# A change to a kernel

A Trainium2 kernel in raw Bass. Each change is traced through the code before it is run; then its result is given, and at the end why.

## The inputs

From the reference program:

~~~python
D_MODEL = 1024
BATCH = 1
SEQ = 256
DEPTH = 2
D_MIX = D_MODEL
D_GROUP = D_MIX // 4
HEAD_DIM = 64
RET_HEADS = D_GROUP // HEAD_DIM
ML_HEADS = D_GROUP // HEAD_DIM
CHUNK = 128
S5_CH = 16
S5_GROUPS = D_GROUP // S5_CH
S5_STATE = 64
HY_ORDER = 2
HY_EMB = 33
HY_BANDS = (HY_EMB - 1) // 2
HY_FFN = 64
HY_FAST_DECAY = 0.3
HY_SLOW_DECAY = 1.5
HY_TARGET = 1e-2
SHORT_CONV = 3
D_FF = 2816
N_EXPERTS = 8
TOP_K = 2
D_FF_EXPERT = 3584
ROPE_BASE = 10000.0
EPS = 1e-5
DN_ALPHA = (2 * DEPTH) ** 0.25
DN_BETA = (8 * DEPTH) ** -0.25
N_DENSE = (DEPTH + 1) // 2
N_MOE = DEPTH // 2
RET_COLS = 4 * D_GROUP
S5_COLS = D_GROUP
HY_COLS = (HY_ORDER + 1) * D_GROUP
ML_COLS = 4 * D_GROUP + 4 * ML_HEADS
D_IN = RET_COLS + S5_COLS + HY_COLS + ML_COLS
kernel_name = "hybrid_parallel_heads_encoder"
~~~

The reference program's inputs, by name, type and shape:

~~~text
x: float32 [1, 256, 1024]
ln_in_w: float32 [1024]
ln_in_b: float32 [1024]
w_in: float32 [2, 1024, 3088]
w_out: float32 [2, 1024, 1024]
ret_gn_w: float32 [2, 256]
s5_a_re: float32 [2, 2, 16, 64]
s5_a_im: float32 [2, 2, 16, 64]
s5_log_dt: float32 [2, 2, 16]
s5_b_re: float32 [2, 16, 64, 16]
s5_b_im: float32 [2, 16, 64, 16]
s5_c_re: float32 [2, 2, 16, 16, 64]
s5_c_im: float32 [2, 2, 16, 16, 64]
s5_d: float32 [2, 256]
s5_w_glu: float32 [2, 256, 256]
hy_conv_w: float32 [2, 3, 768]
hy_conv_b: float32 [2, 768]
hy_w1: float32 [2, 33, 64]
hy_b1: float32 [2, 64]
hy_w2: float32 [2, 64, 64]
hy_b2: float32 [2, 64]
hy_w3: float32 [2, 64, 1024]
hy_freq: float32 [2, 64]
hy_bias: float32 [2, 2, 256]
ml_conv_w: float32 [2, 3, 512]
ml_conv_b: float32 [2, 512]
ml_gate_b: float32 [2, 4, 4]
ml_gn_w: float32 [2, 256]
ln1_w: float32 [2, 1024]
ln1_b: float32 [2, 1024]
ln2_w: float32 [2, 1024]
ln2_b: float32 [2, 1024]
ffn_w1: float32 [1, 1024, 2816]
ffn_w3: float32 [1, 1024, 2816]
ffn_w2: float32 [1, 2816, 1024]
moe_router: float32 [1, 1024, 8]
moe_w1: float32 [1, 8, 1024, 3584]
moe_w3: float32 [1, 8, 1024, 3584]
moe_w2: float32 [1, 8, 3584, 1024]
~~~

## The kernel

This version passes the check below. Parts that the changes do not touch are left out, as marked.

~~~python
import math
from contextlib import ExitStack
import numpy as np
import concourse.bass as bass
from concourse import mybir
F32 = mybir.dt.float32
F32R = mybir.dt.float32r
I32 = mybir.dt.int32
ALU = mybir.AluOpType
ACT = mybir.ActivationFunctionType
AX = mybir.AxisListType
P = 128
D = 1024
L = 256
TT = L // P
KT = D // P
DEPTH = 2
DG = 256
# ... lines 19 to 24 left out
NE = 8
EPS = 1e-5
ALPHA = (2 * DEPTH) ** 0.25
FC = 256
NC_FF = D_FF // FC
NC_E = D_FFE // FC
SLOTS = 4
SLOT = 3 * KT * FC
MIX = KT * 512
CH = NE * NC_E
HS = KT // 2
UPW = 2 * KT * FC
# ... lines 37 to 41 left out
POS = {u: p for p, u in enumerate(UNITS)}
UNIT_BANK = (5, 6, 5, 6, 5, 6, 5, 6, 5, 6, 5, 1, 2)
VW = H * (HD + 1)
VO = VW + DG
WIN_LOADS = ((0, (0, 3)), (1, (8, 9)), (2, (10, 11)), (1, (1, 2)), (2, (6, 7)), (0, (4, 5)))
# ... lines 47 to 52 stand in the diff
NEG = -1.0e30
def columns(sizes):
    at, out = 0, {}
# ... lines 56 to 72 stand in the diff
        place_of = {}
# ... lines 74 to 79 stand in the diff
        def bc(ap, axis, n):
            shape = list(ap.shape)
            shape.insert(axis, n)
            return ap.unsqueeze(axis).broadcast_to(shape)
        ring = [sb(f"ring{i}", [P, SLOT]) for i in range(SLOTS)]
        h = sb("h", [P, TT, D])
        lnb = sb("lnb", [P, 2 * D])
        cst = sb("cst", [P, CONST_W])
# ... lines 88 to 94 stand in the diff
        spec = sb("spec", [P, 2, TT, 512])
        sc = sb("sc", [P, 2048])
        small = sb("small", [P, 360])
        over = sb("over", [P, 8], I32)
        def over_sb(name, under, first, shape):
            return nc.alloc_sbuf_tensor_at(name, shape, F32R, offset=place_of[under] + 4 * first)
        xs = f"ring{SPLIT_SLOT}"
        ff_x = [over_sb("ff_x_hi", "hT", 0, [P, KT, L]), over_sb("ff_x_lo", xs, 0, [P, KT, L])]
        ff_up = [over_sb(f"ff_up_{n}", xs, (1 + i) * KT * L, [P, 2, KT, P]) for i, n in enumerate(("hi", "lo"))]
        ff_w2 = [over_sb(f"ff_w2_{n}", "lnb", i * D, [P, D]) for i, n in enumerate(("hi", "lo"))]
        ff_mid = [over_sb(f"ff_mid_{n}", "sc", 1024 + i * 512, [P, 2, L]) for i, n in enumerate(("hi", "lo"))]
        ex_w2_hi = [over_sb(f"ex_w2_hi{i}", a, 0, [P, 2 * D]) for i, a in enumerate(("spec", "hT"))]
        ex_mid = [over_sb("ex_mid_hi", "cv", 2048, [P, 2, L]), over_sb("ex_mid_lo", "uT", 0, [P, 2, L])]
        assert UPW <= CONST["rot_c"][0] and 2 * KT * P <= PAR["gate_w"][0]
        ex_up_hi = over_sb("ex_up_hi", "cst", 0, [P, KT, 2 * FC])
        assert all(place_of[f"ring{i}"] == place_of["ring0"] + 4 * i * SLOT for i in range(SLOTS))
        win = [nc.alloc_sbuf_tensor_at(f"win{i}", [P, MIX], F32, offset=place_of["ring0"] + 4 * i * MIX)
               for i in range(3)]
        ring_lo = [over_sb(f"ring_lo{i}", f"ring{i}", 0, [P, SLOT]) for i in range(SLOTS)]
        ex_x = [[over_sb(f"ex_x{i}_{n}", a, q * KT * P, [P, KT, P]) for q, n in enumerate(("hi", "lo"))]
                for i, a in enumerate(("cv", "pr", "lnb"))]
        assert 3 * D <= PAR["gate_w"][0]
        y_hi, y_lo = over_sb("y_hi", "yT", 0, [P, D]), over_sb("y_lo", "pr", 2 * D, [P, D])
        assert CONST["pick"][0] == CONST["pos"][0] + 2 * L and H * P == 512
        h_hi = [over_sb("h_hi0", "yT", D, [P, D]), over_sb("h_hi1", "cst", CONST["pos"][0], [P, D])]
        h_lo = over_sb("h_lo", "h", 0, [P, TT, D])
        pick_x = over_sb("pick_x", "sc", 1024, [P, TT, 2 * P])
        place = [over_sb(f"place{i}", "sc", 1536 + i * 256, [P, L]) for i in range(2)]
        bank = [ctx.enter_context(nc.psum_tensor(f"bank{i}", [P, 512], F32)) for i in range(8)]
        def K(name, rows=P):
            a, b = CONST[name]
            return cst[0:rows, a:b]
# ... lines 127 to 129 left out
        ident = K("ident")
        decay = K("decay").rearrange("p (h j) -> p h j", h=H)
        dft = [K(n).rearrange("p (t f) -> p t f", t=TT) for n in ("dft_c", "dft_s")]
        idft = [K(n).rearrange("p (t f) -> p t f", t=TT) for n in ("idft_c", "idft_s")]
        window = K("window").rearrange("p (t c) -> p t c", t=TT)
        rot = [K(n).rearrange("p (t c) -> p t c", t=TT) for n in ("rot_c", "rot_s")]
        z_feat = cst[64:97, CONST["pick"][0]:CONST["pick"][0] + L]
        w1_feat = pr[64:97, PAR["hy_w12"][0]:PAR["hy_w12"][1]]
# ... lines 138 to 144 stand in the diff
        rtmp = lnf[:, 1024:1536]
        cen = lnf[:, 0:512]
        sqr = lnf[:, 512:1024]
        ytm = [a.rearrange("p (t c) -> p t c", t=TT) for a in (sc[:, 0:512], lnf[:, 1024:1536])]
        st = sc[:, 512:1536].rearrange("p (b m n) -> p b m n", b=2, m=2)
        ztm = sc[:, 0:512].rearrange("p (t c) -> p t c", t=TT)
# ... lines 151 to 160 left out
        onerow = K("ones", H)[:, 0:1].broadcast_to([H, L])
        wmask = cvf[:, 0:1024].rearrange("p (q d b n) -> p q d b n", q=2, d=2, b=2)
        wml = sc[:, 256:1792].rearrange("p (q b n) -> p q b n", q=2, b=6)
# ... lines 164 to 184 left out
        s5c = W("s5_c").rearrange("p (r j c) -> p r j c", r=2, c=32)
        s5b = W("s5_b").rearrange("p (t r m) -> p t r m", t=2, r=2)
# ... lines 187 to 198 left out
        rt = [vo[:, 16 * i:16 * i + 16].rearrange("p (t e) -> p t e", t=2) for i in range(8)]
        posx = vo[:, 128:160].rearrange("p (t e) -> p t e", t=2)
        comb = vo[:, 160:192].rearrange("p (t e) -> p t e", t=2)
        cmp1 = vo[:, 192:320].rearrange("p (t a b) -> p t a b", t=2, a=8)
        cmp2 = vo[:, 320:448].rearrange("p (t a b) -> p t a b", t=2, a=8)
# ... lines 204 to 209 stand in the diff
        s_pos = sem("positions_in")
        win_in = [sem(f"win{i}_loaded") for i in range(3)]
        loaded = [sem(f"ffn_slot{i}_loaded") for i in range(SLOTS)]
        freed = sem("ffn_chunk_split")
# ... lines 214 to 216 left out
        ln_var, ln_rstd, h_ready, ht_ps, ht_ready = (
            sem("ln_var"), sem("ln_rstd"), sem("h_ready"), sem("ht_transposed"), sem("ht_ready"))
        mix_ready = sem("residual_psum")
# ... lines 220 to 251 left out
        q_res = sem("residual_scaled")
        q_lg, q_l, q_ex, q_sel, q_pos, q_px = (
            sem("router_logits"), sem("router_centred"), sem("router_exp"), sem("router_selected"),
            sem("router_pos_psum"), sem("router_done"))
        e_pr, e_mt, e_mh, e_wh, e_wl, e_uh, e_ul, e_uu, e_xh = (
            sem("ex_mid_f32"), sem("ex_mid_transposed"), sem("ex_mid_hi"), sem("ex_w2_hi"), sem("ex_w2_split"),
            sem("ex_up_hi_ready"), sem("ex_up_split"), sem("ex_up_used"), sem("ex_x_hi"))
        e_p, e_g, e_xg, e_tm, e_t, e_sil, e_mid, e_dn, e_y, e_sc, e_acc = (
            sem("ex_onehot"), sem("ex_gather_psum"), sem("ex_x"), sem("ex_place_psum"), sem("ex_place"),
# ... lines 261 to 267 stand in the diff
        def ff_use(i):
            return FF_SLOTS[i % 3], 16 * (i // 3 + 1)
        def win_use(l, j):
            b = (WIN_LOADS[j] if j < 6 else WOUT_LOADS[j - 6])[0]
            order = [w[0] for w in WIN_LOADS] + [w[0] for w in WOUT_LOADS]
            return b, 16 * (l * order.count(b) + order[:j + 1].count(b))
# ... lines 274 to 292 left out
        def _(sp):
            def load_ff(i):
                s, _ = ff_use(i)
# ... lines 296 to 298 left out
            def load_win(l, j):
                b, _ = win_use(l, j)
                if j >= 3:
                    before = WIN_LOADS[{3: 1, 4: 2, 5: 0}[j]] if j < 6 else WIN_LOADS[j - 3]
                    sp.wait_ge(pj, 13 * l + POS[before[1][1]] + 1)
# ... lines 304 to 328 left out
            sp.dma_start(cst[:, first.stop:CONST_W], const[:, first.stop:CONST_W]).then_inc(s_pos, 16)
# ... lines 330 to 343 left out
            sp.wait_ge(mix_ready, 2)
# ... lines 345 to 369 left out
            sp.wait_ge(mix_ready, 4)
            for c in range(2, 4):
                load_first(c)
            def load_chunk(g):
                sp.wait_ge(e_uu, 2 * (g + 1 - SLOTS))
                load_up(g, moe[g % CH])
                if g > SLOTS:
                    sp.wait_ge(e_dn, g + (2 - SLOTS))
                    load_w2(g - 1, moe[(g - 1) % CH])
            def load_last_w2(g):
                sp.wait_ge(e_dn, g + (2 - SLOTS))
                load_w2(g - 1, moe[(g - 1) % CH])
# ... lines 382 to 388 stand in the diff
                load_up(CH, moe[0])
                for g in range(CH + 1, 2 * CH):
                    load_chunk(g)
                load_last_w2(2 * CH)
                sp.wait_ge(e_uu, 2 * NC_E * (2 * NE - 1))
# ... lines 394 to 400 left out
        def _(po):
            nc.gpsimd.memset(mhalf, -0.5).then_inc(init, 1)
            po.wait_ge(init, 1)
            for n in range(NLN):
                if n in (1, 3):
                    l = n // 2
                    if l:
                        po.wait_ge(f_sum, 2)
# ... lines 409 to 411 left out
                    for i in range(8):
                        po.wait_ge(b_x, 2 * (8 * l + i + 1))
                        T = s5_table(i)
                        nc.gpsimd.tensor_tensor(T, T, s5_work[2 + i % 2], ALU.add).then_inc(b_sum, 1)
                    for m in range(2):
                        k = n - 1 + m
                        po.wait_ge(n_var, k + 1)
                        nc.gpsimd.tensor_tensor(hrstd, hvar, mhalf, ALU.pow).then_inc(n_rstd, 1)
                for i, t in enumerate(TILES[n]):
# ... lines 421 to 431 stand in the diff
                            k = 4 * j + q
                            ins = tr(bank[HT_BANK[n] + 2 * t + j][:, q * P:(q + 1) * P], h[:, t, k * P:(k + 1) * P],
# ... lines 434 to 442 stand in the diff
                if k == 0:
                    pe.wait_ge(s_par, 16 * (l + 1))
                    pe.wait_ge(s_pos, 16)
                    mm(pb[0][0:64, 0:L], w1_feat, z_feat, start=True, stop=True).then_inc(f_mm, 1)
                elif k == 1:
                    pe.wait_ge(f_sin, 2 * l + 1)
                    mm(pb[1][0:64, 0:L], W("hy_w12", 64), fx[3], start=True, stop=True).then_inc(f_mm, 1)
                elif k < 6:
# ... lines 451 to 456 left out
                    mm(pb[j % 2][:, :], fx[3][:, (j // 2) * P:(j // 2 + 1) * P],
                       W("hy_w3", 64)[:, (j % 2) * 512:(j % 2 + 1) * 512], start=True, stop=True).then_inc(f_raw, 1)
# ... lines 459 to 478 left out
            def unit(l, i):
                p = POS[i]
                b = bank[UNIT_BANK[p]]
                before = [q for q in range(p) if UNIT_BANK[q] == UNIT_BANK[p]]
# ... lines 483 to 669 left out
            def out_product(l, group, b):
# ... lines 671 to 676 left out
                t, hf = b // 2, b % 2
# ... lines 678 to 692 left out
                if done[(l, b)] + done.get((l, b ^ 1), 0) == 8:
                    ins.then_inc(mix_ready, 1)
            def mix_0():
                pe.wait_ge(ht_ready, 4)
# ... lines 697 to 782 left out
            def mix_1():
                pe.wait_ge(ht_ready, 12)
# ... lines 785 to 859 left out
            def dense():
                NU = 2 * NC_FF
                def up(u):
                    for w in range(2):
                        pe.wait_ge(d_ul, 2 * u + w + 1)
                        for k in range(KT):
                            for n, (i, j) in enumerate(SPLIT):
                                ins = mm(bank[4 + u % 2][:, w * L:(w + 1) * L], ff_up[j][:, w, k, :],
                                         ff_x[i][:, k, :], start=(k == 0 and n == 0), stop=(k == KT - 1 and n == 2))
                        ins.then_inc(d_up, 1)
                def down(u):
                    pe.wait_ge(d_mid, 2 * u + 2)
                    for t in range(TT):
                        for hf in range(2):
                            for n, (i, j) in enumerate(SPLIT):
                                ins = mm(bank[2 * t + hf][:, :], ff_mid[i][:, u % 2, t * P:(t + 1) * P],
                                         ff_w2[j][:, hf * 512:(hf + 1) * 512], start=False,
                                         stop=(u == NU - 1 and n == 2))
                        if u == NU - 1 and t == 0:
                            ins.then_inc(d_half, 1)
# ... lines 880 to 885 left out
                    if u < len(PRE1):
                        pre(1, PRE1[u])
                down(NU - 1)
# ... lines 889 to 915 stand in the diff
                elif q >= 2:
                    pe.wait_ge(e_xg, 4 * m + q - 1)
                for i in range(2):
                    k = 2 * q + i
                    for t in range(TT):
                        for n, part in enumerate((h_hi[t], h_lo[:, t, :])):
                            ins = mm(bank[6 + q % 2][:, i * 2 * P:(i + 1) * 2 * P], part[:, k * P:(k + 1) * P],
                                     pick_x[:, t, :], start=(t == 0 and n == 0), stop=(t == 1 and n == 1))
                ins.then_inc(e_g, 1)
            def placing(x):
                pe.wait_ge(e_xg, 4 * (x // 2) + 3)
                if x % 2:
                    pe.wait_ge(e_acc, 4 * (x - 1))
                for t in range(TT):
                    one = pick_x[:, t, (x % 2) * P:(x % 2 + 1) * P]
                    ins = tr(bank[6][:, t * P:(t + 1) * P], one.bitcast(F32), ident)
                ins.then_inc(e_tm, 1)
            def scatter(x, q0):
                if q0 == 0:
                    pe.wait_ge(e_yl, x * 2 + 2)
                    last = x % NE == NE - 1
                    pe.wait_ge(e_t, x + 1 if last else x + 2)
                for q in (q0, q0 + 1):
                    if q >= 2:
                        pe.wait_ge(e_acc, x * 4 + (q - 1))
                    for n, part in enumerate((y_hi, y_lo)):
                        ins = mm(bank[6 + q % 2][:, :], place[x % 2][:, (q // 2) * P:(q // 2 + 1) * P],
                                 part[:, (q % 2) * 512:(q % 2 + 1) * 512], start=(n == 0), stop=(n == 1))
                    ins.then_inc(e_sc, 1)
            def up(g, carried):
                x, c = g // NC_E, g % NC_E
                b = bank[4 + g % 2]
# ... lines 948 to 956 stand in the diff
                            ins = mm(b[:, :], ex_x[x % 3][x_][:, k, :], (ex_up_hi, lo)[w_][:, k, :],
                                     start=(k == 0 and m == 0), stop=(k == KT - 1 and m == 2))
                    ins.then_inc(e_uu, 1)
            def mid_transposes(g):
                pe.wait_ge(e_pr, g + 1)
                for f in range(2):
                    ins = tr(bank[4 + g % 2][:, f * P:(f + 1) * P], mid[:, f * P:(f + 1) * P], ident)
                ins.then_inc(e_mt, 1)
            def down(g):
# ... lines 966 to 969 left out
                for hf in range(2):
                    for f in range(2):
                        o = f * D + hf * 512
                        w2 = (ex_w2_hi[g % 2][:, o:o + 512], lo[:, UPW + o:UPW + o + 512])
                        for m, (a, b) in enumerate(SPLIT):
                            ins = mm(bank[2 * (x % 2) + hf][:, :], ex_mid[a][:, g % 2, f * P:(f + 1) * P], w2[b],
                                     start=(c == 0 and f == 0 and m == 0),
                                     stop=(c == NC_E - 1 and f == 1 and m == 2))
                ins.then_inc(e_dn, 1)
            pe.sem_inc(e_dn, 2)
# ... lines 980 to 994 stand in the diff
                        if c == 7:
                            placing(x + 1)
                    elif x < x0 + NE - 1:
                        if c == 7:
                            pe.wait_ge(e_acc, 4 * x)
                        if 7 <= c < 11:
                            gather((x + 1) // 2, c - 7)
                        if c == 11:
                            placing(x + 1)
                mid_transposes(b * CH + CH - 1)
                down(b * CH + CH - 1)
# ... lines 1006 to 1020 stand in the diff
                            bank[HT_BANK[n] + 2 * t + j][:, :].rearrange("p (q n) -> p q n", q=4), ACT.Copy
                            ).then_inc(ht_ready, 1)
            def pre(l, k):
# ... lines 1024 to 1034 left out
                elif k == 11:
                    ac.wait_ge(s_par, 16 * (l + 1))
                    act(s5v[0], W("log_dt"), ACT.Exp).then_inc(c_dt, 1)
# ... lines 1038 to 1040 left out
                    act(s5v[6], s5v[3], ACT.Sin, scale=TURN).then_inc(c_exp, 1)
                    ac.wait_ge(ach, l + 1)
                    ac.wait_ge(s_pos, 16)
                    act(s5v[7], s5v[5], ACT.Sin, scale=-TURN, bias=K("halfpi")).then_inc(c_exp, 1)
                elif 13 <= k < 21:
# ... lines 1046 to 1055 left out
                    act(b[:, 1], tfr, ACT.Sin, scale=TURN).then_inc(t_tab, 1)
                    act(b[:, 0], tfr, ACT.Abs).then_inc(t_tab, 1)
                    ac.wait_ge(t_tab, 3 * v + 2)
                    act(b[:, 0], b[:, 0], ACT.Sin, scale=-TURN, bias=K("halfpi")).then_inc(t_tab, 1)
# ... lines 1060 to 1062 left out
            def take_unit(l, i):
                b = bank[UNIT_BANK[POS[i]]]
                ac.wait_ge(pj, 13 * l + POS[i] + 1)
                if i == 0:
                    act(uT[:, :, :], b[:, :].rearrange("p (t n) -> p t n", t=2), ACT.Copy).then_inc(u_ev, 1)
                elif i < 6:
                    for q in range(2):
                        t = 2 * (i - 1) + q
                        act(cv[:, t, :], b[:, q * L:(q + 1) * L], ACT.Identity,
                            scale=conv_w[:, t, 1:2], bias=conv_w[:, t, 3:4]).then_inc(cv_c, 1)
# ... lines 1073 to 1076 left out
                else:
                    t = i - 10
                    act(v65[:, t, :, 0:HD], b[:, 0:256].rearrange("p (a c) -> p a c", a=H), ACT.Copy)
                    act(vo_t[:, t, VW:VO], b[:, 256:512], ACT.Sigmoid).then_inc(vo_ev, 1)
# ... lines 1081 to 1084 left out
            def hyena(l, n):
                u = 2 * l + n
                ac.wait_ge(z_tr, u + 1)
                act(sc[:, 0:512], bank[0][:, :], ACT.Copy).then_inc(z_tm, 1)
# ... lines 1089 to 1094 left out
            def ret_qk(l):
                for half in range(2):
                    ac.wait_ge(r_tr, 2 * l + half + 1)
                    act(qkT[:, 2 * half:2 * half + 2, :], bank[4 + half][:, :].rearrange("p (q n) -> p q n", q=2),
                        ACT.Copy).then_inc(r_qk, 1)
            def ml_gates(l, j):
                ac.wait_ge(m_gt, 2 * l + j + 1)
                ac.wait_ge(b_y, 8 * l + 2)
                act(g4[:, 2 * j:2 * j + 2, :], bank[4][0:H, :].rearrange("p (k n) -> p k n", k=2),
                    ACT.Copy).then_inc(m_g4, 1)
            def ml_log(l):
                ac.wait_ge(m_abs, l + 1)
                act(ex, ex, ACT.Exp, scale=-1.0).then_inc(m_exp, 1)
# ... lines 1108 to 1126 left out
            def s5_take_y(l):
                ac.wait_ge(b_y, 8 * (l + 1))
                act(ring[2][:, 0:512], bank[7][:, :], ACT.Copy).then_inc(b_ysb, 1)
# ... lines 1130 to 1178 left out
            def mix_1():
# ... lines 1180 to 1206 left out
                head_out(3, 4, W("ml_gn"), 6)
            def split_up(q, s):
                wt = ring[s][:, 0:UPW].rearrange("p (k n) -> p k n", k=KT)
                act(ex_up_hi[:, HS * q:HS * (q + 1), :], wt[:, HS * q:HS * (q + 1), :], ACT.Copy).then_inc(e_uh, 1)
            def ff_up_hi(u, w):
# ... lines 1212 to 1214 left out
                wt = ring[s][:, 0:2 * KT * FC].rearrange("p (k w n) -> p k w n", k=KT, w=2)
                act(ff_up[0][:, w], wt[:, :, w, (u % 2) * P:(u % 2 + 1) * P], ACT.Copy).then_inc(d_uh, 1)
            evacuate_h(0)
            for l in range(DEPTH):
# ... lines 1219 to 1222 left out
                if l == 1:
                    ac.wait_ge(mix_ready, 4)
                    ac.wait_ge(up_in[MOE_SLOTS[0]], 16)
                    for q in range(2):
# ... lines 1227 to 1232 stand in the diff
                if l == 0:
                    for u in range(2 * NC_FF):
                        if u < 2 * NC_FF - 1:
                            ac.wait_ge(d_up, 2 * u + 1)
# ... lines 1237 to 1243 left out
                        ac.wait_ge(d_pr, u + 1)
                        act(ff_mid[0][:, u % 2, :], mid, ACT.Copy).then_inc(d_mh, 1)
                        if u:
                            ac.wait_ge(d_dn, u)
# ... lines 1248 to 1256 stand in the diff
                ac.wait_ge(e_g, 4 * m + (q + 1))
                for i in range(2):
                    ins = act(ex_x[(2 * m + i) % 3][0][:, 2 * q:2 * q + 2, :],
                              bank[6 + q % 2][:, :].rearrange("p (k e s) -> p k e s", k=2, e=2)[:, :, i, :], ACT.Copy)
                ins.then_inc(e_xh, 1)
            def take_y(x):
                ac.wait_ge(e_dn, x * NC_E + NC_E + 2)
                for q in range(2):
                    act(y_hi[:, q * 512:(q + 1) * 512], bank[2 * (x % 2) + q][:, :], ACT.Copy).then_inc(e_y, 1)
            def mid_hi(g):
                ac.wait_ge(e_mt, g + 1)
                act(ex_mid[0][:, g % 2, :], bank[4 + g % 2][:, 0:L], ACT.Copy).then_inc(e_mh, 1)
            def all_experts(b):
                x0 = b * NE
                if b:
                    ac.wait_ge(up_in[MOE_SLOTS[CH % SLOTS]], 16 * (CH // SLOTS + 1))
                    ac.wait_ge(e_uu, 2 * CH)
                    for q in range(2):
                        split_up(q, MOE_SLOTS[CH % SLOTS])
                for q in range(4):
                    take_x(x0 // 2, q)
                for i in range(CH):
# ... lines 1279 to 1281 left out
                    more = i < CH - 1
                    if i:
                        mid_hi(g - 1)
                    if 8 <= c < 12 and x % 2 and x < x0 + NE - 1:
# ... lines 1286 to 1295 left out
                    ac.wait_ge(e_dn, g + 1)
                    act(ex_w2_hi[g % 2][:, :], ring[here][:, UPW:SLOT], ACT.Copy).then_inc(e_wh, 1)
                    if c == 1 and x > x0:
                        take_y(x - 1)
# ... lines 1300 to 1305 stand in the diff
        @block.vector
        def _(ve):
            tt, ts, stt = nc.vector.tensor_tensor, nc.vector.tensor_scalar, nc.vector.scalar_tensor_tensor
            count = [0]
            def link(ins):
                count[0] += 1
                ins.then_inc(dch, 1)
                ve.wait_ge(dch, count[0])
            def layer_norm(n, src, ready):
                def stats(t):
# ... lines 1316 to 1319 left out
                    ts(var[:, t:t + 1], mv[:, t, 1:2], EPS, None, ALU.add).then_inc(ln_var, 1)
                def centre(t):
                    for c in range(2):
                        part = slice(c * 512, (c + 1) * 512)
                        ins = stt(out=h[:, t, part], in0=src(t, c), scalar=mv[:, t, 0:1], in1=ln_home(n)[:, part],
                                  op0=ALU.subtract, op1=ALU.mult)
                    link(ins)
                def scale(i, t):
                    ve.wait_ge(ln_rstd, 2 * n + i + 1)
                    stt(out=h[:, t, :], in0=h[:, t, :], scalar=rstd[:, t:t + 1], in1=ln_home(n)[:, D:2 * D],
                        op0=ALU.mult, op1=ALU.add).then_inc(h_ready, 1)
# ... lines 1331 to 1342 left out
            def mixed(l):
                def ready(i, t):
                    ve.wait_ge(mix_ready, 2 * l + i + 1)
# ... lines 1346 to 1350 left out
            def dense_done(i, t):
                if i == 0:
                    ve.wait_ge(d_half, 1)
# ... lines 1354 to 1358 left out
            def pre(l, k):
                fx, filt, pm, rnorm, pb = fx_[l], filt_[l], pm_[l], rnorm_[l], pre_bank[l]
                if k in (0, 1):
# ... lines 1362 to 1369 left out
                    ts(fx[2], fx[2], 3.1415925, -3.1415925, ALU.min, ALU.max).then_inc(f_red, 1)
                elif k < 6:
# ... lines 1372 to 1377 left out
                    tt(filt[:, t, o], pb[j % 2][:, :].rearrange("p (d c) -> p d c", d=2),
                       bc(window[:, t, :], 1, 2), ALU.mult).then_inc(f_win, 1)
# ... lines 1380 to 1390 left out
                elif k == 11:
                    dt_, x1, th, tf, rr, _, sn, cs, n1, n2, n3 = s5v
# ... lines 1393 to 1398 left out
                    tt(tf, th, tf, ALU.subtract).then_inc(c_th, 1)
# ... lines 1400 to 1425 left out
                elif k < 21:
# ... lines 1427 to 1433 left out
                    elif l == 0:
                        ve.wait_ge(s_pos, 16)
# ... lines 1436 to 1444 left out
                    tt(tfr, ph, kk, ALU.subtract).then_inc(t_ph, 1)
            def conv(l, i):
# ... lines 1447 to 1458 left out
            def rotary(l, i):
# ... lines 1460 to 1472 left out
                tt(rq[:, t, :], rq[:, t, :], rtmp, ALU.add).then_inc(rot_ev, 1)
            def gates(l):
                ve.wait_ge(pj, 13 * l + POS[12] + 1)
                tt(gts, bank[UNIT_BANK[POS[12]]][:, 0:32].rearrange("p (t g) -> p t g", t=2), bc(W("gate_b"), 1, TT),
                   ALU.add).then_inc(gate_ev, 1)
            def hyena_product(l, n):
# ... lines 1479 to 1493 left out
                tt(t4[2], t4[2], t4[3], ALU.add).then_inc(z_pr, 1)
# ... lines 1495 to 1502 left out
            def head_norm(m, o):
# ... lines 1504 to 1509 left out
                ts(hvar, hvar, 1.0 / HD, EPS, ALU.mult, ALU.add).then_inc(n_var, 1)
# ... lines 1511 to 1533 left out
            def ml_rows_b(l):
# ... lines 1535 to 1544 left out
                stt(out=nmrow, in0=acum, scalar=-1.0, in1=crow, op0=ALU.mult, op1=ALU.subtract).then_inc(m_rows, 1)
# ... lines 1546 to 1588 left out
            def s5_tile_products(l, i):
# ... lines 1590 to 1600 left out
                tt(p2.rearrange("p s d n -> p (s d) n"), T4, bc(b[:, L:2 * L], 1, 4), ALU.mult).then_inc(b_p, 1)
            def s5_tile_scan(l, i):
# ... lines 1603 to 1624 left out
                tt(x1, T, bc(p1[:, 1], 1, 2), ALU.mult).then_inc(b_x, 1)
# ... lines 1626 to 1758 left out
            def up_lo(g, q, s):
# ... lines 1760 to 1762 left out
                tt(ring_lo[s][:, half], ring[s][:, half], hi.bitcast(F32), ALU.subtract).then_inc(e_ul, 1)
            def ff_up_lo(u, w):
                ve.wait_ge(d_uh, 2 * u + w + 1)
                wt = ring[ff_use(u // 2)[0]][:, 0:2 * KT * FC].rearrange("p (k w n) -> p k w n", k=KT, w=2)
                tt(ff_up[1][:, w], wt[:, :, w, (u % 2) * P:(u % 2 + 1) * P], ff_up[0][:, w].bitcast(F32),
                   ALU.subtract).then_inc(d_ul, 1)
            layer_norm(0, of(h), lambda i, t: ve.wait_ge(s_x[t], 16))
            for l in range(DEPTH):
                ve.wait_ge(ht_ready, 8 * l + 4)
# ... lines 1772 to 1776 left out
                if l == 0:
                    ff_up_lo(0, 0)
                    for i, t in enumerate(TILES[1]):
                        for j in range(2):
                            ve.wait_ge(ht_ready, 4 + 2 * i + j + 1)
                            k, c = 4 * j, t * P
                            tt(ff_x[1][:, k:k + 4, c:c + P],
                               bank[HT_BANK[1] + 2 * t + j][:, :].rearrange("p (q n) -> p q n", q=4),
                               ff_x[0][:, k:k + 4, c:c + P].bitcast(F32), ALU.subtract).then_inc(d_x, 1)
                    ff_up_lo(0, 1)
                    for u in range(2 * NC_FF):
# ... lines 1788 to 1794 left out
                        tt(ff_mid[1][:, u % 2, :], mid, ff_mid[0][:, u % 2, :].bitcast(F32), ALU.subtract
                           ).then_inc(d_mid, 1)
                        ve.wait_ge(d_wh, u + 1)
                        w2 = ring[ff_use(u // 2)[0]][:, 2 * KT * FC + (u % 2) * D:][:, 0:D]
                        tt(ff_w2[1][:, :], w2, ff_w2[0][:, :].bitcast(F32), ALU.subtract).then_inc(d_mid, 1)
# ... lines 1800 to 1805 left out
                            pre_norm(1)
                    layer_norm(2, lambda t, c: bank[2 * t + c][:, :], dense_done)
                    for k in range(7, 11):
                        pre(1, k)
# ... lines 1810 to 1855 stand in the diff
            def add(x, q0):
                for q in (q0, q0 + 1):
                    ve.wait_ge(e_sc, x * 4 + (q + 1))
                    part = acc[:, q // 2, (q % 2) * 512:(q % 2 + 1) * 512]
                    stt(out=part, in0=bank[6 + q % 2][:, :], scalar=comb[:, q // 2, x % NE:x % NE + 1], in1=part,
                        op0=ALU.mult, op1=ALU.add).then_inc(e_acc, 1)
            def x_lo(m, q):
                ve.wait_ge(e_xh, 4 * m + (q + 1))
                for i in range(2):
                    x_ = ex_x[(2 * m + i) % 3]
                    k = slice(2 * q, 2 * q + 2)
                    ins = tt(x_[1][:, k, :], bank[6 + q % 2][:, :].rearrange("p (k e s) -> p k e s", k=2, e=2)[:, :, i, :],
                             x_[0][:, k, :].bitcast(F32), ALU.subtract)
                ins.then_inc(e_xg, 1)
            def take_y_lo(x):
                for q in range(2):
                    ve.wait_ge(e_y, x * 2 + (q + 1))
                    tt(y_lo[:, q * 512:(q + 1) * 512], bank[2 * (x % 2) + q][:, :],
                       y_hi[:, q * 512:(q + 1) * 512].bitcast(F32), ALU.subtract).then_inc(e_yl, 1)
            def mid_lo(g):
                ve.wait_ge(e_mh, g + 1)
                tt(ex_mid[1][:, g % 2, :], bank[4 + g % 2][:, 0:L], ex_mid[0][:, g % 2, :].bitcast(F32),
                   ALU.subtract).then_inc(e_mid, 1)
            def w2_lo(g):
                s = MOE_SLOTS[g % SLOTS]
                ve.wait_ge(e_wh, g + 1)
                tt(ring_lo[s][:, UPW:SLOT], ring[s][:, UPW:SLOT], ex_w2_hi[g % 2][:, :].bitcast(F32),
                   ALU.subtract).then_inc(e_wl, 1)
            def all_experts(b):
                x0 = b * NE
                if b:
# ... lines 1887 to 1895 stand in the diff
                    after = MOE_SLOTS[(g + 1) % SLOTS]
                    more = i < CH - 1
                    if i:
                        mid_lo(g - 1)
                        w2_lo(g - 1)
                    if c == 2 and x > x0:
                        take_y_lo(x - 1)
                    if c in (4, 6) and x > x0:
                        add(x - 1, c - 4)
                    if x % 2 == 0:
                        if c == 8:
                            placed(x + 1)
                    elif x < x0 + NE - 1:
# ... lines 1909 to 1913 left out
                        if c == 12:
                            placed(x + 1)
                    if more:
                        up_lo(g + 1, 0, after)
                    ve.wait_ge(e_sil, g + 1)
# ... lines 1919 to 1924 stand in the diff
                add(x0 + NE - 1, 0)
                add(x0 + NE - 1, 2)
                ve.wait_ge(e_acc, 4 * (x0 + NE))
            all_experts(0)
# ... lines 1929 to 1935 stand in the diff
    c = np.zeros((P, CONST_W), np.float64)
    def put(name, a, rows=P):
        s, e = CONST[name]
        c[0:rows, s:e] = np.asarray(a).reshape(rows, e - s)
# ... lines 1940 to 1943 left out
    put("decay", gamma[None, :, None] ** np.abs(j[None, None, :] - P - p[:, None, None]) * HD ** -0.5)
    f = np.arange(L)
    for n, fn in (("c", np.cos), ("s", np.sin)):
        put("dft_" + n, fn(2 * np.pi * tok[:, :, None] * (f + 0.5) / (2 * L)))
        put("idft_" + n, fn(2 * np.pi * (tok[:, :, None] + 0.5) * f / (2 * L)) / L)
    rates = np.abs(np.linspace(math.log(1e-2) / 1.5, math.log(1e-2) / 0.3, DG))
    put("window", np.exp(-(tok[:, :, None] / (L - 1.0)) * rates))
    half = HD // 2
    ang = tok[:, :, None] * 10000.0 ** (-np.arange(half) / half)
    put("rot_c", np.concatenate([np.cos(ang), np.cos(ang)], -1))
    put("rot_s", np.concatenate([-np.sin(ang), np.sin(ang)], -1))
    put("mask_fw", np.where(p[:, None] <= p[None, :], 0.0, NEG))
    put("mask_bw", np.where(p[:, None] >= p[None, :], 0.0, NEG))
    put("before", p[:, None] < p[None, :])
    put("iota", np.tile(p, (P, 1)))
    put("ident", np.eye(P))
    put("ones", np.ones((P, P)))
# ... lines 1961 to 1963 left out
    put("pos", np.tile(np.stack([f, L - 1 - f]).reshape(1, -1), (P, 1)))
    put("pick", np.kron(np.eye(H), np.ones((1, P))), H)
    s, _ = CONST["pick"]
    c[64:97, s:s + L] = np.concatenate([t[None], np.cos(bands[:, None] * w), -np.sin(bands[:, None] * w)], 0)
    put("m0", tok != 0)
# ... lines 1969 to 1975 stand in the diff
    out = np.zeros((DEPTH, P, PAR_W), np.float32)
    for l in range(DEPTH):
        o = out[l]
        def put(name, v, rows=P):
            s, e = PAR[name]
            o[0:rows, s:e] = np.asarray(v).reshape(rows, e - s)
        cw = np.concatenate([a["hy_conv_w"][l], a["ml_conv_w"][l]], 1)
        cb = np.concatenate([a["hy_conv_b"][l], a["ml_conv_b"][l]])[None]
        put("conv", np.concatenate([cw, cb]).reshape(4, 10, P).transpose(2, 1, 0))
        put("hy_bias", a["hy_bias"][l].reshape(2, 2, P).transpose(2, 0, 1))
        for n, k in (("ret_gn", "ret_gn_w"), ("ml_gn", "ml_gn_w"), ("s5_d", "s5_d")):
            put(n, a[k][l].reshape(2, P).T)
        for n in ("a_re", "a_im"):
            put(n, a["s5_" + n][l].reshape(2, 8, P).transpose(2, 1, 0))
        dt = np.repeat(a["s5_log_dt"][l].reshape(2, 8, 2, 1), N_STATE, 3)
        put("log_dt", dt.reshape(2, 8, P).transpose(2, 1, 0))
        cc = np.zeros((2, N_STATE, 2, 8, 2, 2, S5_CH), np.float32)
        bb = np.zeros((4, 2, S5_CH, 2, 2, 2, N_STATE), np.float32)
        for r, n in enumerate(("re", "im")):
# ... lines 1995 to 2027 left out
        .transpose(1, 0, 2).reshape(P, MIX) for w in WIN_LOADS]) for l in range(DEPTH)])
# ... lines 2029 to 2046 left out
~~~

## The check

Each version is built for the chip and then run in the instruction-level simulator with its race detector on. The run must end, and the outputs must be finite and agree with the reference within bounds. A version can fail by a data race, a semaphore race, a deadlock, NaN or inf, wrong values, a read of memory that it has not written, or a refusal by the build. The simulator fills memory that was never written with NaN and refuses most reads of bytes that still belong to an earlier tile. The race detector takes semaphore waits and drains, with what follows from them, as order. Queue order serves between TensorE's matmuls and transposes, except in the row-tile case below; on another engine it does not order a compute instruction's write after an earlier compute instruction's read, whatever the distance. It also counts as data races, when nothing orders them, two engines on one PSUM bank and 32-partition quadrant, reads included; two matmuls from different row tiles of one tiling mode into one bank and quadrant; and two Pool instructions in which different Q7 cores both read or both write the same 16 partitions, the cores being counted from each operand's start partition. A wait on an engine's compute instruction covers its earlier compute instructions. Most reads of SBUF or PSUM bytes last written under another tensor's name are refused, padding included.

## Change 1, to the kernel above

~~~diff
--- before.py
+++ after.py
@@ -47,6 +47,7 @@
 WOUT_LOADS = ((1, 2), (2, 7))
 TILES = ((0, 1), (1, 0), (0, 1), (1, 0), (0, 1))
 HT_BANK = (0, 4, 0, 0)
+LINE = 64
 MAGIC = 12582912.0
 TURN = 6.2831850
 INV2PI = 1.0 / (2.0 * math.pi)
@@ -56,17 +57,16 @@
     for name, n in sizes:
         out[name] = (at, at + n)
         at += n
-    return out, at
+    return out, -(-at // LINE) * LINE
 CONST, CONST_W = columns([
     ("decay", H * 3 * P), ("dft_c", 512), ("dft_s", 512), ("idft_c", 512), ("idft_s", 512),
     ("window", 512), ("rot_c", 128), ("rot_s", 128), ("mask_fw", P), ("mask_bw", P), ("before", P),
     ("iota", P), ("ident", P), ("ones", P), ("pos", 2 * L), ("pick", H * P),
-    ("m0", 2), ("nm0", 2), ("halfpi", 1), ("lower", NE * NE), ("alpha", P)])
+    ("m0", 2), ("nm0", 2), ("halfpi", 1), ("lower", NE * NE)])
 PAR, PAR_W = columns([
-    ("conv", 10 * 4), ("hy_bias", 4), ("ret_gn", 2), ("ml_gn", 2), ("s5_d", 2),
-    ("a_re", 16), ("a_im", 16), ("log_dt", 16), ("s5_c", 2 * 16 * 32), ("s5_b", 512), ("glu", 512),
-    ("hy_w12", 64), ("hy_w3", 1024), ("hy_b1", 1), ("hy_b2", 1), ("hy_freq", 1),
-    ("gate_w", KT * 16), ("gate_b", 16), ("router", KT * NE)])
+    ("s5_c", 2 * 16 * 32), ("s5_b", 512), ("glu", 512), ("hy_w3", 1024), ("hy_w12", 64), ("gate_w", KT * 16),
+    ("router", KT * NE), ("gate_b", 16), ("a_re", 16), ("a_im", 16), ("log_dt", 16), ("conv", 10 * 4), ("hy_bias", 4),
+    ("ret_gn", 2), ("ml_gn", 2), ("s5_d", 2), ("hy_b1", 1), ("hy_b2", 1), ("hy_freq", 1)])
 def trunk(nc, x, ln, const, par, w_in, w_out, ffn, moe, tab, out):
     ctx = ExitStack()
     with ctx:
@@ -74,6 +74,7 @@
         def sb(name, shape, dt=F32):
             tensor = ctx.enter_context(nc.sbuf_tensor(name, shape, dt))
             place_of[name] = nc.sbuf_base - 4 * math.prod(shape[1:])
+            assert name in ("lead", "over") or place_of[name] % (4 * LINE) == 128
             return tensor
         def sem(name):
             return ctx.enter_context(nc.semaphore(name))
@@ -88,7 +89,7 @@
         pr = sb("pr", [P, PAR_W])
         hT = sb("hT", [P, KT, L])
         ret = sb("ret", [P, 2048])
-        vo = sb("vo", [P, TT * VO])
+        vo = sb("vo", [P, -(-TT * VO // LINE) * LINE])
         uT = sb("uT", [P, 2, L])
         cv = sb("cv", [P, 10, L])
         yT = sb("yT", [P, KT, L])
@@ -138,7 +139,7 @@
         conv_w = W("conv").rearrange("p (t j) -> p t j", j=4)
         vg = ret[:, 0:1024].rearrange("p (t c) -> p t c", t=TT)
         qkT = ret[:, 1024:2048].rearrange("p (f n) -> p f n", f=4)
-        vo_t = vo[:, :].rearrange("p (t c) -> p t c", t=TT)
+        vo_t = vo[:, 0:TT * VO].rearrange("p (t c) -> p t c", t=TT)
         v65 = vo_t[:, :, 0:VW].rearrange("p t (a c) -> p t a c", a=H)
         lnf = lnb[:, :]
         rq = lnf[:, 0:1024].rearrange("p (t c) -> p t c", t=TT)
@@ -204,6 +205,7 @@
         rt1 = vo[:, 448:456]
         sil = [sc[:, i * 256:(i + 1) * 256] for i in range(2)]
         mid = sc[:, 512:768]
+        alpha_id = sc[:, 768:768 + P]
         acc = ret[:, :].rearrange("p (t d) -> p t d", t=2)
         s_id, s_cst, s_par, s_ln = sem("identity_in"), sem("const_in"), sem("params_in"), sem("ln_in")
         s_x = [sem(f"x_in{t}") for t in range(TT)]
@@ -261,7 +263,7 @@
             sem("ex_silu"), sem("ex_mid"), sem("ex_down"), sem("ex_y"), sem("ex_scatter_psum"),
             sem("ex_accumulated"))
         e_yl, q_hi, q_lo = sem("ex_y_split"), sem("moe_h_hi"), sem("moe_h_split")
-        d_half = sem("ffn_down_first_tokens")
+        d_half, d_id = sem("ffn_down_first_tokens"), sem("ffn_scaled_identity")
         s_out = sem("out_written")
         def ln_home(n):
             return ret[:, :] if n == 2 else lnb[:, :]
@@ -382,7 +384,7 @@
             for g in range(SLOTS, CH):
                 load_chunk(g)
             load_last_w2(CH)
-            sp.wait_ge(q_px, 1)
+            sp.wait_ge(q_px, 2)
             crowded = sp.value_load(over[0:1, 0:1], min_val=0, max_val=1)
             with sp.If(crowded == 1):
                 sp.wait_ge(e_uu, 2 * (CH + 1 - SLOTS))
@@ -421,11 +423,22 @@
                     po.wait_ge(ln_var, 2 * n + i + 1)
                     nc.gpsimd.tensor_tensor(rstd[:, t:t + 1], var[:, t:t + 1], mhalf[:, 0:1], ALU.pow
                                             ).then_inc(ln_rstd, 1)
+                if n == 3:
+                    for i, t in enumerate(TILES[n]):
+                        po.wait_ge(q_res, i + 1)
+                        po.wait_ge(q_hi, i + 1)
+                        nc.gpsimd.tensor_tensor(h_lo[:, t, :], h[:, t, :], h_hi[t][:, :].bitcast(F32), ALU.subtract
+                                                ).then_inc(q_lo, 1)
         @block.tensor
         def _(pe):
             mm, tr = nc.tensor.matmul, nc.tensor.transpose
+            def keep_busy(count, b):
+                for _ in range(count):
+                    mm(bank[b][:, 0:P], ident, ident, start=True, stop=True)
             def transposes_of_h(n):
                 for i, t in enumerate(TILES[n]):
+                    if n == 3 and i:
+                        keep_busy(6, 7)
                     pe.wait_ge(h_ready, 2 * n + i + 1)
                     for j in range(2):
                         for q in range(4):
@@ -434,9 +447,9 @@
                                      ident)
                         ins.then_inc(ht_ps, 1)
                     if n == 1:
-                        pe.wait_ge(s_pos, 16)
+                        pe.wait_ge(d_id, 1)
                         for hf in range(2):
-                            mm(bank[2 * t + hf][:, :], K("alpha"), h[:, t, hf * 512:(hf + 1) * 512],
+                            mm(bank[2 * t + hf][:, :], alpha_id, h[:, t, hf * 512:(hf + 1) * 512],
                                start=True, stop=False)
             def pre(l, k):
                 fx, fsq, pm, pb = fx_[l], fsq_[l], pm_[l], pre_bank[l]
@@ -889,27 +902,35 @@
                 for k in range(7, 11):
                     pre(1, k)
             pe.wait_ge(s_id, 16)
+            keep_busy(10, 7)
             transposes_of_h(0)
             mix_0()
+            keep_busy(18, 7)
             transposes_of_h(1)
             dense()
             transposes_of_h(2)
             mix_1()
+            keep_busy(22, 7)
             transposes_of_h(3)
-            pe.wait_ge(ht_ready, 16)
             rw = W("router").rearrange("p (k n) -> p k n", k=KT)
-            for t in range(TT):
+            for i, t in enumerate(TILES[3]):
+                if i:
+                    keep_busy(4, 4)
                 for k in range(KT):
+                    if k % HS == 0:
+                        pe.wait_ge(ht_ready, 12 + 2 * i + k // HS + 1)
                     ins = mm(bank[6][:, t * NE:(t + 1) * NE], hT[:, k, t * P:(t + 1) * P], rw[:, k, :],
                              start=(k == 0), stop=(k == KT - 1))
             ins.then_inc(q_lg, 1)
+            keep_busy(12, 4)
             pe.wait_ge(q_sel, 1)
             sel = rt[1]
-            mm(bank[7][:, 0:NE], K("before"), sel[:, 0, :], start=True, stop=True)
-            mm(bank[7][:, NE:2 * NE], K("ones"), sel[:, 0, :], start=True, stop=False)
-            mm(bank[7][:, NE:2 * NE], K("before"), sel[:, 1, :], start=False, stop=True)
-            mm(bank[7][:, 2 * NE:3 * NE], K("ones"), sel[:, 0, :], start=True, stop=False)
-            mm(bank[7][:, 2 * NE:3 * NE], K("ones"), sel[:, 1, :], start=False, stop=True).then_inc(q_pos, 1)
+            mm(bank[5][:, 0:NE], K("before"), sel[:, 0, :], start=True, stop=True)
+            mm(bank[5][:, NE:2 * NE], K("ones"), sel[:, 0, :], start=True, stop=False)
+            mm(bank[5][:, NE:2 * NE], K("before"), sel[:, 1, :], start=False, stop=True).then_inc(q_pos, 1)
+            mm(bank[5][:, 2 * NE:3 * NE], K("ones"), sel[:, 0, :], start=True, stop=False)
+            mm(bank[5][:, 2 * NE:3 * NE], K("ones"), sel[:, 1, :], start=False, stop=True).then_inc(q_pos, 1)
+            keep_busy(6, 4)
             def gather(m, q):
                 if q == 0:
                     pe.wait_ge(e_p, m + 1)
@@ -948,9 +969,11 @@
                 lo = ring_lo[MOE_SLOTS[g % SLOTS]][:, 0:UPW].rearrange("p (k n) -> p k n", k=KT)
                 for q in range(2):
                     pe.wait_ge(e_ul, 2 * g + (q + 1))
-                    if c == 0:
-                        pe.wait_ge(e_xg, 4 * (x // 2) + 2 * (q + 1))
                     for k in range(HS * q, HS * (q + 1)):
+                        if g % CH == 0 and k in (2, 4):
+                            gather(x // 2, k // 2 + 1)
+                        if c == 0 and k % 2 == 0:
+                            pe.wait_ge(e_xg, 4 * (x // 2) + k // 2 + 1)
                         if carried and k == 2:
                             mid_transposes(g - 1)
                         for m, (x_, w_) in enumerate(SPLIT):
@@ -980,15 +1003,16 @@
             def all_experts(b):
                 x0 = b * NE
                 pe.wait_ge(q_lo, TT)
-                for q in range(4):
+                for q in range(2):
                     gather(x0 // 2, q)
-                placing(x0)
                 for i in range(CH):
                     g = b * CH + i
                     x, c = g // NC_E, g % NC_E
                     up(g, i > 0)
                     if i:
                         down(g - 1)
+                    else:
+                        placing(x0)
                     if x > x0 and c in (3, 5):
                         scatter(x - 1, c - 3)
                     if x % 2 == 0:
@@ -1006,15 +1030,21 @@
                 scatter(x0 + NE - 1, 0)
                 scatter(x0 + NE - 1, 2)
             all_experts(0)
+            pe.wait_ge(q_px, 2)
             crowded = pe.value_load(over[0:1, 0:1], min_val=0, max_val=1)
             with pe.If(crowded == 1):
                 all_experts(1)
         @block.scalar
         def _(ac):
             act = nc.scalar.activation
+            def keep_h(t):
+                act(h_hi[t][:, :], h[:, t, :], ACT.Copy).then_inc(q_hi, 1)
+                act(acc[:, t, :], h[:, t, :], ACT.Copy, scale=ALPHA).then_inc(q_res, 1)
             def evacuate_h(n):
                 dst = ff_x[0] if n == 1 else hT
                 for i, t in enumerate(TILES[n]):
+                    if n == 3 and i:
+                        keep_h(TILES[3][0])
                     for j in range(2):
                         ac.wait_ge(ht_ps, 4 * n + 2 * i + j + 1)
                         act(dst[:, 4 * j:4 * j + 4, t * P:(t + 1) * P],
@@ -1227,6 +1257,7 @@
                         split_up(q, MOE_SLOTS[0])
                 if l == 0:
                     ac.wait_ge(mix_ready, 2)
+                    act(alpha_id, ident, ACT.Copy, scale=ALPHA).then_inc(d_id, 1)
                     for w in range(2):
                         ff_up_hi(0, w)
                 evacuate_h(2 * l + 1)
@@ -1248,9 +1279,7 @@
                         w2 = ring[ff_use(u // 2)[0]][:, 2 * KT * FC + (u % 2) * D:][:, 0:D]
                         act(ff_w2[0][:, :], w2, ACT.Copy).then_inc(d_wh, 1)
                     evacuate_h(2)
-            act(acc, h[:, :, :], ACT.Copy, scale=ALPHA).then_inc(q_res, 1)
-            for t in range(TT):
-                act(h_hi[t][:, :], h[:, t, :], ACT.Copy).then_inc(q_hi, 1)
+            keep_h(TILES[3][1])
             ac.wait_ge(q_l, 1)
             act(rt[2], rt[2], ACT.Exp).then_inc(q_ex, 1)
             def take_x(m, q):
@@ -1300,6 +1329,7 @@
                 mid_hi(b * CH + CH - 1)
                 take_y(x0 + NE - 1)
             all_experts(0)
+            ac.wait_ge(q_px, 2)
             crowded = ac.value_load(over[0:1, 0:1], min_val=0, max_val=1)
             with ac.If(crowded == 1):
                 all_experts(1)
@@ -1810,46 +1840,36 @@
             lg, sel, el = rt[0], rt[1], rt[2]
             for q in range(2):
                 up_lo(0, q, MOE_SLOTS[0])
-            ve.wait_ge(q_res, 1)
-            for t in range(TT):
-                ve.wait_ge(q_hi, t + 1)
-                tt(h_lo[:, t, :], h[:, t, :], h_hi[t][:, :].bitcast(F32), ALU.subtract).then_inc(q_lo, 1)
             ve.wait_ge(q_lg, 1)
-            ve.wait_ge(mix_ready, 4)
             link(nc.vector.tensor_copy(lg, bank[6][:, 0:16].rearrange("p (t e) -> p t e", t=2)))
+            other, own = bc(lg, 2, NE), bc(lg, 3, NE)
+            tt(cmp1, other, own, ALU.is_gt)
+            link(tt(cmp2, other, own, ALU.is_equal))
+            link(tt(cmp2, cmp2, bc(K("lower").rearrange("p (a b) -> p a b", a=NE), 1, TT), ALU.mult))
+            link(tt(cmp1, cmp1, cmp2, ALU.add))
+            link(nc.vector.tensor_reduce(rt[3], cmp1, AX.X, ALU.add))
+            ts(sel, rt[3], 1.5, None, ALU.is_lt).then_inc(q_sel, 1)
+            ve.wait_ge(q_sel, 1)
+            ts(rt[4], sel, -4096.0, 4096.0, ALU.mult, ALU.add)
             link(nc.vector.tensor_reduce(rt1[:, 0:2], lg, AX.X, ALU.max))
             tt(el, lg, bc(rt1[:, 0:2], 2, NE), ALU.subtract).then_inc(q_l, 1)
-            for t in range(TT):
-                a, b = bc(lg[:, t, :], 1, NE), bc(lg[:, t, :], 2, NE)
-                tt(cmp1[:, t], a, b, ALU.is_gt)
-                ins = tt(cmp2[:, t], a, b, ALU.is_equal)
-            link(ins)
-            for t in range(TT):
-                ins = tt(cmp2[:, t], cmp2[:, t], K("lower").rearrange("p (a b) -> p a b", a=NE), ALU.mult)
-            link(ins)
-            link(tt(cmp1, cmp1, cmp2, ALU.add))
-            for t in range(TT):
-                ins = nc.vector.tensor_reduce(rt[3][:, t, :], cmp1[:, t], AX.X, ALU.add)
-            link(ins)
-            ts(sel, rt[3], 1.5, None, ALU.is_lt).then_inc(q_sel, 1)
-            ve.wait_ge(q_sel, 1)
-            ve.wait_ge(q_ex, 1)
-            link(tt(el, el, sel, ALU.mult))
-            link(nc.vector.tensor_reduce(rt1[:, 2:4], el, AX.X, ALU.add))
-            link(nc.vector.reciprocal(rt1[:, 4:6], rt1[:, 2:4]))
-            tt(comb[:, :, 0:NE], el, bc(rt1[:, 4:6], 2, NE), ALU.mult)
             ve.wait_ge(q_pos, 1)
-            link(ts(rt[4], sel, -4096.0, 4096.0, ALU.mult, ALU.add))
-            link(nc.vector.tensor_reduce(rt1[:, 6:7], bank[7][:, 16:24], AX.X, ALU.max))
-            link(ts(over[:, 0:1], rt1[:, 6:7], P + 0.5, None, ALU.is_gt))
-            tt(posx[:, :, 0:NE], rt[4], bank[7][:, 0:16].rearrange("p (t e) -> p t e", t=2), ALU.add).then_inc(q_px, 1)
+            tt(posx[:, :, 0:NE], rt[4], bank[5][:, 0:16].rearrange("p (t e) -> p t e", t=2), ALU.add).then_inc(q_px, 1)
             ve.wait_ge(q_px, 1)
+            def gates_and_total():
+                ve.wait_ge(q_ex, 1)
+                link(tt(el, el, sel, ALU.mult))
+                link(nc.vector.tensor_reduce(rt1[:, 2:4], el, AX.X, ALU.add))
+                link(nc.vector.reciprocal(rt1[:, 4:6], rt1[:, 2:4]))
+                link(tt(comb[:, :, 0:NE], el, bc(rt1[:, 4:6], 2, NE), ALU.mult))
+                ve.wait_ge(q_pos, 2)
+                link(nc.vector.tensor_reduce(rt1[:, 6:7], bank[5][:, 16:24], AX.X, ALU.max))
+                ts(over[:, 0:1], rt1[:, 6:7], P + 0.5, None, ALU.is_gt).then_inc(q_px, 1)
+                ve.wait_ge(q_px, 2)
             def prepare(m):
-                for t in range(TT):
-                    for i in range(2):
-                        e = (2 * m + i) % NE
-                        ins = ts(pick_x[:, t, i * P:(i + 1) * P], K("iota"), posx[:, t, e:e + 1], None, ALU.is_equal)
-                ins.then_inc(e_p, 1)
+                e = 2 * m % NE
+                tt(pick_x[:, :, :].rearrange("p t (i s) -> p t i s", i=2), bc(bc(K("iota"), 1, 2), 1, TT),
+                   bc(posx[:, :, e:e + 2], 3, P), ALU.is_equal).then_inc(e_p, 1)
             def placed(x):
                 ve.wait_ge(e_tm, x + 1)
                 nc.vector.tensor_copy(place[x % 2][:, :], bank[6][:, 0:L]).then_inc(e_t, 1)
@@ -1887,9 +1907,10 @@
                     for q in range(2):
                         up_lo(CH, q, MOE_SLOTS[CH % SLOTS])
                 prepare(x0 // 2)
+                if not b:
+                    gates_and_total()
                 for q in range(4):
                     x_lo(x0 // 2, q)
-                placed(x0)
                 for i in range(CH):
                     g = b * CH + i
                     x, c = g // NC_E, g % NC_E
@@ -1919,6 +1940,8 @@
                     tt(mid, sil[g % 2], bank[4 + g % 2][:, L:2 * L], ALU.mult).then_inc(e_pr, 1)
                     if more:
                         up_lo(g + 1, 1, after)
+                    if i == 0:
+                        placed(x0)
                 w2_lo(b * CH + CH - 1)
                 mid_lo(b * CH + CH - 1)
                 take_y_lo(x0 + NE - 1)
@@ -1929,7 +1952,7 @@
             crowded = ve.value_load(over[0:1, 0:1], min_val=0, max_val=1)
             with ve.If(crowded == 1):
                 ts(posx, posx, float(P), None, ALU.subtract).then_inc(q_px, 1)
-                ve.wait_ge(q_px, 2)
+                ve.wait_ge(q_px, 3)
                 all_experts(1)
             layer_norm(4, of(acc), lambda i, t: None)
 def constants():
@@ -1969,7 +1992,6 @@
     put("nm0", -1.0 * (tok != 0))
     put("halfpi", np.full((P, 1), math.pi / 2 - 1e-7))
     e = np.arange(NE)
-    put("alpha", ALPHA * np.eye(P))
     put("lower", np.tile((e[None, :] < e[:, None]).reshape(1, -1), (P, 1)))
     return c.astype(np.float32)
 def parameters(a):
~~~

### Trace

1. Hunks in order.
- `LINE = 64`: `CONST_W`, `PAR_W` and `vo` are padded to 64 words. `alpha` is dropped, `PAR` is reordered, and `sb` gains an alignment assert.
- `vo_t` is sliced; `alpha_id = sc[:, 768:896]`; new semaphore `d_id`.
- SP, PE and ACT wait `q_px` 2 before `value_load(over)`.
- Pool computes `h_lo`, waiting on `q_res` and `q_hi`.
- PE: `keep_busy` into banks 7 and 4; the residual matmul uses `alpha_id`; router with finer `ht_ready` waits; positions move from bank 7 to bank 5, with `q_pos` incremented twice; gathers 2 and 3 move into `up`; `placing(x0)` moves after the first `up`.
- ACT: `keep_h(t)` per tile; writes `alpha_id`.
- DVE: routing reordered, `gates_and_total` added, one 4-D `prepare`, `placed(x0)` moved, `q_px` 3.
- `put("alpha")` is removed.

2. Alignment assert. Does `ring0` start at 128 mod 256? The name `lead` appears in the assert, but no printed line allocates it. Sizes are multiples of 64 words: SLOT 6144, h 2048, padded cst, pr and vo (1032 becomes 1088). `small` has 360 words, but only `over` follows it, and `over` is exempt. The base address is not printed. The printed lines do not settle it.

3. `PAR` asserts. `gate_w` starts at 1024+512+512+1024+64 = 3136. `3 * D` = 3072 ≤ 3136 and 2048 ≤ 3136 both hold. `router` sits at 3264, above the `ex_x` and `y_lo` overlays. The loads of the padding are not printed.

4. `alpha_id`. ACT writes it after `ac.wait_ge(mix_ready, 2)`, once the mixer's use of `sc` has fed the out product. PE reads it behind `pe.wait_ge(d_id, 1)`. In the dense phase `mid` is 512:768 and `ff_mid` starts at 1024, so 768:896 is free. `ident` reaches ACT through PE's `s_id` wait. Closed.

5. `keep_busy` into bank 7.
- The call of 10 precedes any other PSUM use of that bank.
- The calls of 18 and 22 follow the mixers. The out products consumed `yT`, so the PSUM readers that feed it are behind them; those lines are left out.
- The call of 6 runs in n = 3, where `HT_BANK[3]` = 0 uses banks 0 to 3.
- All calls use full 128-row tiles, so no row-tile conflict arises.

6. `keep_busy` into bank 4 (counts 4, 12, 6). The last printed reader is `head_out(3, 4, ...)`, before `mix_ready` 4. The next writer is `up(0)`, on PE in queue order. The DVE reads banks 6 and 5 meanwhile. No second engine touches bank 4.

7. Router. For i = 0, t = 1 the waits are `ht_ready` 13 and 14; for i = 1, t = 0 they are 15 and 16. `evacuate_h(3)` increments in the same tile order, j = 0 covering k 0 to 3. The t = 0 group starts after the t = 1 group stopped, so `start=True` clears bits only. `q_lg` rides the last matmul.

8. `keep_h` and Pool.
- `keep_h(1)` runs after ACT waited `ht_ps` 14, which follows `h_ready` 7. `keep_h(0)` follows `ht_ps` 16.
- Pool's in-place write of `h[:, 1]` waits on `q_res` 1, so ACT's reads and, through `ht_ps`, PE's transposes of that tile are behind it. Tile 0 closes the same way with `q_res` 2.
- Both Pool instructions start at partition 0 and touch disjoint bytes.
- The Pool output is float32r in SBUF. On whether Pool may write that dtype, the Trainium skill does not say.
- `acc` is first updated in `add`, downstream of `q_lo` 2 through gather. Ordered.

9. Bank 5, PE side. After `pe.wait_ge(q_sel, 1)` five matmuls issue back to back. The third carries `.then_inc(q_pos, 1)`, so `q_pos` = 1. The fourth and fifth, `mm(bank[5][:, 2 * NE:3 * NE], K("ones"), sel[:, 0, :], ...)` and its partner, write columns 16:24 on all 128 partitions with no wait in front. The fifth makes `q_pos` = 2.

10. Bank 5, DVE side. `ve.wait_ge(q_pos, 1)` is followed by `tt(posx[:, :, 0:NE], rt[4], bank[5][:, 0:16]..., ALU.add)`. Is this read ordered against matmuls four and five?
- A wait on value 1 covers the third matmul and earlier ones only.
- `ve.wait_ge(q_pos, 2)` lies inside `gates_and_total()`, called after `prepare(0)`, later than the read.
- The other direction has no edge either: PE does not wait on `q_px` before matmul four.
- The columns differ (0:16 against 16:24), but bank and quadrants are the same. The Trainium skill, page "PSUM — Partial Sum Buffer", states that a different address in the same bank and quadrant still collides, and that guards must go by bank and quadrant.
- In the passing version the single `q_pos` increment sat on the last matmul, so every write was covered.

No printed line closes this. A TensorE write and a VectorE read of bank 5 are unordered on every schedule, and the check counts that as a data race.

11. A smaller point in the same place. `ts(rt[4], sel, ...)` lost its `link`, but the next instruction is linked, and a wait covers earlier instructions. `rt[4]` is ordered before its read.

12. Remaining places.
- Banks 6 and 7: gather(0, 0) waits `e_p` 1, after the DVE's linked copy of bank 6.
- In `up(0)`: k = 0 waits `e_xg` 1. At k = 2, gather q = 2 waits `e_xg` 1, then `e_xg` 2 is awaited. At k = 4, gather q = 3 waits `e_xg` 2, then 3. k = 6 waits 4.
- `x_lo` q = 0 to 3 precede the DVE loop, and `gates_and_total` needs only `q_ex` and `q_pos` 2, so no cycle forms.
- `placing(0)` waits `e_xg` 3 and writes bank 6, last read by `x_lo` q = 2. `placed(0)` follows in trip 0.
- `up(1)` writes bank 5 after `e_xg` waits that follow the max read, since the reduce is linked.
- `q_px`: 1 for posx, 2 for over, 3 for the subtract, and the waits match.
- The dropped `ve.wait_ge(mix_ready, 4)` is implied by `q_lg`.
- `prepare` has three free dims; `posx` e:e+2 is at most 8 within 16.

13. Weighing. The build has two open points that the printed lines do not settle: the alignment assert and the float32r output on Pool. Neither is shown to fail. The bank 5 conflict of step 10 is certain from printed lines on every schedule. The forecast is a data race between the `posx` read and the last two position matmuls.

Verdict before the run: it fails with a data race (chance of passing: 6 in 100).

### Result

The version failed with a data race.

~~~text
PsumBankConflict: PSUM bank conflict (core 0): DVE READ(bank5) and the earlier PE WRITE(bank5) both use PSUM bank 5, partitions 0-31, and nothing orders them: the earlier instruction is PE instruction #2349 and engine DVE is only synchronized with PE instructions through #2347.
Prior Instruction I-3862 :  PE Matmult out=[dt.float32@bank5_set+16:[[512, 128], [1, 8]]] in=[dt.float32@vo_set+24:[[1088, 128], [1, 8]], dt.float32@cst_set+4992:[[6272, 128], [1, 128]]] start_tensor_calc=False stop_tensor_calc=True tile_size=(128, 128) tile_position=(0, 0)  update:S[router_pos_psum]++1
Current Instruction I-18724 : DVE TensorTensor wait:S[router_pos_psum]>=1 out=[dt.float32@vo_set+128:[[1088, 128], [16, 2], [1, 8]]] in=[dt.float32@vo_set+64:[[1088, 128], [1, 16]], dt.float32@bank5_set:[[512, 128], [1, 16]]] op=AluOpType.add  update:S[router_done]++1
~~~

## Trying a fix

Step 10 found it: DVE's `posx` read of bank 5 waits only for `router_pos_psum` 1, synchronizing it through PE #2347, while PE #2349, the fifth matmul, writes columns 16:24. Moving the total to evacuated bank 3 separates them and keeps the early first increment.

~~~diff
--- before.py
+++ after.py
@@ -929,6 +929,6 @@
             mm(bank[5][:, NE:2 * NE], K("ones"), sel[:, 0, :], start=True, stop=False)
             mm(bank[5][:, NE:2 * NE], K("before"), sel[:, 1, :], start=False, stop=True).then_inc(q_pos, 1)
-            mm(bank[5][:, 2 * NE:3 * NE], K("ones"), sel[:, 0, :], start=True, stop=False)
-            mm(bank[5][:, 2 * NE:3 * NE], K("ones"), sel[:, 1, :], start=False, stop=True).then_inc(q_pos, 1)
+            mm(bank[3][:, 2 * NE:3 * NE], K("ones"), sel[:, 0, :], start=True, stop=False)
+            mm(bank[3][:, 2 * NE:3 * NE], K("ones"), sel[:, 1, :], start=False, stop=True).then_inc(q_pos, 1)
             keep_busy(6, 4)
             def gather(m, q):
@@ -1864,5 +1864,5 @@
                 link(tt(comb[:, :, 0:NE], el, bc(rt1[:, 4:6], 2, NE), ALU.mult))
                 ve.wait_ge(q_pos, 2)
-                link(nc.vector.tensor_reduce(rt1[:, 6:7], bank[5][:, 16:24], AX.X, ALU.max))
+                link(nc.vector.tensor_reduce(rt1[:, 6:7], bank[3][:, 16:24], AX.X, ALU.max))
                 ts(over[:, 0:1], rt1[:, 6:7], P + 0.5, None, ALU.is_gt).then_inc(q_px, 1)
                 ve.wait_ge(q_px, 2)
~~~

Bank 5 now holds only the three matmuls that `q_pos` 1 covers. The router's wait for `ht_ready` 16 puts bank 3's evacuation before the total; `q_pos` 2 guards its read. Expert 0's `down` uses banks 0 and 1, and expert 1's writes to bank 3 come far behind later `e_ul` waits. No count or space changes. What remains is a second fault hidden behind the first, perhaps in the moved gathers, the overflow round or a left-out line. Chance of passing: 82 in 100.

The patched version passed the check.

The pass confirms that the bank 5 race is gone and that no second fault shows in the check; the patched version was not run on a chip. The patch cures the fault: the total lies in a bank that nothing else uses then, and `posx` still starts at the first increment. It adds no wait and gives up no part of the change. The three edited lines were tested only together.

## Why change 1 failed

The deciding rule comes from the message and from the Trainium skill, page "PSUM — Partial Sum Buffer": two engines on one bank and quadrant collide even at disjoint columns. The two agree. The passing kernel also kept all five matmuls in one bank, `bank[7]`, but its one `q_pos` increment sat on the last matmul.

A chip would be harmed whenever the accesses overlap in time: that page reports a collision error and wrong data for the reader (not run on a chip).

The trace in hindsight. Steps 9 and 10 decided it, and both hold. The sums recount: `gate_w` at 3136, `router` at 3264, `vo` 1032 padded to 1088, which the message's `[1088, 128]` confirms.

Steps 3, 5 and 6 rested on left-out lines, as did step 4's ordering of `sc` behind `mix_ready`; the patched version passed with those parts unchanged. The failing version built, so the alignment assert of step 2 holds and the build accepts Pool's float32r output of step 8; that output is not run on a chip. The trace named no second fault, and the patched version showed none.

To carry over. When a semaphore increment is moved to an earlier matmul so that a reader can start sooner, check whether later matmuls still write the same PSUM bank and quadrant before the reader's wait covers them. Disjoint columns give no protection.
